# A change to a kernel

A Trainium2 kernel in Tile. Each change is traced through the code before it is run; then its result is given, and at the end why.

## The inputs

From the reference program:

~~~python
D_MODEL = 1024
BATCH = 1
SEQ = 128
DEPTH = 2
DEC_BATCH = 1
DEC_SEQ = 1024
PAST_LEN = 128
GRID_W = 64
HEAD_DIM = 64
N_ATT_HEADS = 4
ATT_WIDTH = N_ATT_HEADS * 2 * HEAD_DIM
N_FOURIER_GROUPS = 4
FOURIER_GROUP_DIM = 64
FOURIER_WIDTH = N_FOURIER_GROUPS * FOURIER_GROUP_DIM
N_GMLP_HEADS = 4
GMLP_HEAD_DIM = 64
GMLP_WIDTH = N_GMLP_HEADS * GMLP_HEAD_DIM
CHUNK = 128
MIX_WIDTH = ATT_WIDTH + FOURIER_WIDTH + GMLP_WIDTH
IN_WIDTH = 4 * ATT_WIDTH + 2 * FOURIER_WIDTH + 3 * GMLP_WIDTH
ROPE_THETA = 10000.0
DEEPNORM_ALPHA = (2.0 * DEPTH) ** 0.25
DEEPNORM_BETA = (8.0 * DEPTH) ** -0.25
LN_EPS = 1e-5
RMS_EPS = 1e-5
BLOCK_Q = 128
kernel_name = 'hybrid_diffattn_fnet_gmlp_flow_step'
_drawn_inputs = setup_inputs
def setup_inputs(seed: int = 0) -> dict:
    key = jax.random.key(seed)
    ks = jax.random.split(key, 20)
    f32 = jnp.float32
    def nrm(k, shape, s):
        return jax.random.normal(k, shape, f32) * s
    return {
        'x_prompt': nrm(ks[0], (BATCH, SEQ, D_MODEL), 1.0),
        'x_sample': nrm(ks[1], (DEC_BATCH, DEC_SEQ, D_MODEL), 1.0),
        'c': nrm(ks[2], (DEC_BATCH, D_MODEL), 1.0),
        'cache_k': nrm(ks[3], (DEC_BATCH, DEPTH, N_ATT_HEADS, PAST_LEN, 2 * HEAD_DIM), 1.0),
        'cache_v': nrm(ks[4], (DEC_BATCH, DEPTH, N_ATT_HEADS, PAST_LEN, 2 * HEAD_DIM), 1.0),
        'c_ctx': nrm(ks[5], (D_MODEL,), 1.0),
        'w_ada': nrm(ks[6], (DEPTH, D_MODEL, 3 * D_MODEL), D_MODEL ** -0.5),
        'b_ada': nrm(ks[7], (DEPTH, 3 * D_MODEL), 0.02),
        'w_in': nrm(ks[8], (DEPTH, D_MODEL, IN_WIDTH), D_MODEL ** -0.5),
        'w_out': nrm(ks[9], (DEPTH, MIX_WIDTH, D_MODEL), DEEPNORM_BETA * MIX_WIDTH ** -0.5),
        'lam_q1': nrm(ks[10], (DEPTH, HEAD_DIM), 0.1),
        'lam_k1': nrm(ks[11], (DEPTH, HEAD_DIM), 0.1),
        'lam_q2': nrm(ks[12], (DEPTH, HEAD_DIM), 0.1),
        'lam_k2': nrm(ks[13], (DEPTH, HEAD_DIM), 0.1),
        'subln_w': 1.0 + nrm(ks[14], (DEPTH, 2 * HEAD_DIM), 0.02),
        'fourier_w': nrm(ks[15], (DEPTH, N_FOURIER_GROUPS, FOURIER_GROUP_DIM, FOURIER_GROUP_DIM), FOURIER_GROUP_DIM ** -0.5),
        'gmlp_ws': nrm(ks[16], (DEPTH, N_GMLP_HEADS, CHUNK, CHUNK), CHUNK ** -0.5),
        'gmlp_bs': nrm(ks[17], (DEPTH, N_GMLP_HEADS, CHUNK), 0.02),
        'ln_g': 1.0 + nrm(ks[18], (DEPTH, D_MODEL), 0.02),
        'ln_b': nrm(ks[19], (DEPTH, D_MODEL), 0.02),
    }
def setup_inputs(seed=0):
    import zlib
    import numpy as np
    out = dict(_drawn_inputs(seed))
    spreads = {}
    factors = {'cache_k': 6.319,
     'cache_v': 5.984,
     'lam_q1': 8.0,
     'lam_k1': 8.0,
     'lam_q2': 5.034,
     'lam_k2': 4.164,
     'subln_w': 8.0,
     'gmlp_bs': 8.0}
    for name, (base, spread) in spreads.items():
        noise = np.random.default_rng([zlib.crc32(name.encode()), seed]).standard_normal(out[name].shape)
        drawn = base * np.exp(spread * noise) if base else spread * noise
        out[name] = __import__('jax').numpy.asarray(drawn.astype(out[name].dtype))
    for name, factor in factors.items():
        out[name] = (out[name] * factor).astype(out[name].dtype)
    return out
~~~

## The kernel

This version passes the check below. Parts that the changes do not touch are left out, as marked.

~~~python
import math
from contextlib import ExitStack
import numpy as np
import concourse.bass as bass
import concourse.tile as tile
from concourse import mybir
from concourse._compat import with_exitstack
F32 = mybir.dt.float32
F32R = mybir.dt.float32r
AF = mybir.ActivationFunctionType
ALU = mybir.AluOpType
AX = mybir.AxisListType
D = 1024
L = 2
H = 4
SEQ_S = 1024
SEQ_P = 128
NT = 9
TOK = 1152
CH = 384
KT = 8
ALPHA = (2.0 * L) ** 0.25
LN_EPS = 1e-5
RMS_EPS = 1e-5
LAM_INIT = [0.8 - 0.6 * math.exp(-0.3 * l) for l in range(L)]
SWAP = [k ^ 16 for k in range(32)]
PACE = 2
SHARE = [1, 1, 1, 1]
EARLY, LATE = 200, 0
MODS_POOL = (1, 5)
MHEAD = 2
MFILL = 500
START_X = (1, 2, 0, 1, 1, 1, 1, 2)
START_W = (0, 0, 1, 2, 0, 0, 0, 0)
H_POOL = ()
AFF = 3
NACT = ()
NEARLY = 6
FILL = [1500, 1500, 1700, 3000]
U_Q, U_K, U_V, U_G, U_F, U_GF, U_U, U_VM, U_GM = 0, 4, 8, 12, 16, 18, 20, 22, 24
X_TAGS = {"wr": ("wraw", "woraw", "wada", "tabr", "mr", "ba"), "z": ("zz", "sh", "gt", "vT", "gmt", "gmg", "fot", "vs", "bd", "pqp", "ws", "kc", "vc", "Pp", "modacc"), "Q": ("Q", "bdr", "wsr", "h32"),
          "sq": ("sq", "wft", "dftp", "msq", "bds", "cb")}
X_BUFS = {"wr": 2, "z": 3, "Q": 2, "sq": 3, "X": 2}
X_TAGS = {n: t for t, names in X_TAGS.items() for n in names}
def f(ap):
    return ap.bitcast(F32)
@with_exitstack
def backbone_step(ctx, tc, xs, xp, cT, w_ada, b_ada, w_in, w_out, ckT, cv, lamv, wf, wsT, bsT,
                  ln_g, ln_b, cst, rope, dft, y_s, y_p, new_k, new_v):
    nc = tc.nc
    pe, dve, act, pool, sp = nc.tensor, nc.vector, nc.scalar, nc.gpsimd, nc.sync
    cp = ctx.enter_context(tc.tile_pool(name="cp", bufs=1))
    hp = ctx.enter_context(tc.tile_pool(name="hp", bufs=1))
    wp = ctx.enter_context(tc.tile_pool(name="wp", bufs=3))
    bp = ctx.enter_context(tc.tile_pool(name="bp", bufs=1))
    st = ctx.enter_context(tc.tile_pool(name="st", bufs=4))
    ps = ctx.enter_context(tc.tile_pool(name="ps", bufs=1, space=bass.MemoryType.PSUM))
    dr = ctx.enter_context(tc.tile_pool(name="dr", bufs=1, space=bass.MemoryType.DRAM))
    def psS(shape=(128, 3, 512), name="S"):
        return ps.tile(list(shape), F32, name=name, tag="S", bufs=2)
    def psM(shape=(128, 512), name="mm"):
        return ps.tile(list(shape), F32, name=name, tag="mm", bufs=2)
    def tW(shape, name="w", dt=F32R):
        return wp.tile(list(shape), dt, name=name, tag="W", bufs=3)
    def tX(shape, name="x", dt=F32):
        tag = X_TAGS.get(name, "X")
        return wp.tile(list(shape), dt, name=name, tag=tag, bufs=X_BUFS[tag])
    def tB(tag, shape, name, dt=F32R):
        return bp.tile(list(shape), dt, name=name, tag=tag, bufs=2)
    def tR(shape=(128, TOK), name="r", dt=F32):
        return bp.tile(list(shape), dt, name=name, tag="R", bufs=3)
    def tP(shape=(128, TOK), name="p", dt=F32):
        return bp.tile(list(shape), dt, name=name, tag="P", bufs=3)
    def tA(shape=(128, 2, NT, 256), name="a", dt=F32R):
        return bp.tile(list(shape), dt, name=name, tag="A", bufs=1)
    def small(shape, name, bufs=3, dt=F32):
        return st.tile(list(shape), dt, name=name, tag=name, bufs=bufs)
    cs = cp.tile([128, 256], F32, name="cs")
    sp.dma_start(cs, cst[:, 0:256])
    ident, onesm = cs[:, 0:128], cs[:, 128:256]
    rp = cp.tile([128, 2, SEQ_S], F32, name="rp")
    epsr = cp.tile([128, 1], F32, name="epsr")
    halfn = cp.tile([128, 1], F32, name="halfn")
    dve.memset(epsr, RMS_EPS)
    dve.memset(halfn, -0.5)
    sel2 = cp.tile([128, 2, 2], F32, name="sel2")
# ... lines 87 to 89 left out
    csil = cp.tile([128, KT, 2], F32, name="csil")
    cb = tX([128, 34], "cb")
    modT = [cp.tile([128, 2, KT, 2], F32, name=f"modT{l}") for l in range(L)]
    gate_d = dr.tile([L, 2, D], F32, name="gate_d")
    x1_d = [dr.tile([128, D], F32, name=f"x1_{t}") for t in range(NT)]
    mix_d = [dr.tile([128, NT, 6, 128], F32, name=f"mix_{l}") for l in range(L)]
    neglam = cp.tile([128, L], F32, name="neglam")
    subs = cp.tile([128, L], F32, name="subs")
    def silu_c():
        sp.dma_start(cb, cT)
        c_in = cb[:, 0:16]
        e = tX([128, KT * 2], "gt")
        t = act.activation(e, c_in, AF.Tanh, scale=0.5)
        with tc.issue_after(t.ins):
            act.preload_act_table_set("natural_log_exp_and_others")
        dve.tensor_scalar(e, e, 0.5, 0.5, op0=ALU.mult, op1=ALU.add)
        c2 = csil.rearrange("p k c -> p (k c)")
        dve.tensor_tensor(c2, c_in, e, op=ALU.mult)
    def small_consts():
        lt = tB("K", [128, 512], "lamt", F32)
        sp.dma_start(lt, lamv.partition_broadcast(128))
        pr = tB("V", [128, 256], "lamp", F32)
        dve.tensor_tensor(pr, lt[:, 0:256], lt[:, 256:512], op=ALU.mult)
        s = tX([128, 4], "gt")
        dve.tensor_reduce(s, pr.rearrange("p (a d) -> p a d", a=4), axis=AX.X, op=ALU.add)
        act.activation(s, s, AF.Exp)
        for l in range(L):
            dve.scalar_tensor_tensor(neglam[:, l:l + 1], s[:, L + l:L + l + 1], -LAM_INIT[l], s[:, l:l + 1],
                                     op0=ALU.add, op1=ALU.subtract)
            dve.tensor_scalar(subs[:, l:l + 1], cb[:, 32 + l:33 + l], -0.5 * (1.0 - LAM_INIT[l]), None, op0=ALU.mult)
    def mods_bias(l, part):
        ba = tX([2, D], "ba")
        sp.dma_start(ba, b_ada[l, part * D:(part + 1) * D].partition_broadcast(2))
        return ba
    def mods_finish(l, part, acc, ba):
        for n in range(2):
            dve.tensor_tensor(ba[:, n * 512:(n + 1) * 512], acc[n], ba[:, n * 512:(n + 1) * 512], op=ALU.add)
        if part == 2:
            sp.dma_start(gate_d[l], ba)
            return
        pt = psM((128, KT, 2), "modt")
        for kt in range(KT):
            pe.transpose(pt[:, kt, :], ba[:, kt * 128:(kt + 1) * 128], ident[0:2, 0:2])
        if part == 1:
            dve.tensor_scalar(modT[l][:, 1], pt, 1.0, None, op0=ALU.add)
        else:
            dve.tensor_copy(modT[l][:, 0], pt)
    def mods(l, part):
        acc = [tX([128, D], "macc") for _ in range(2)]
        for kt in range(KT):
            w = tX([128, D], "wada")
            sp.dma_start(w, w_ada[l, kt * 128:(kt + 1) * 128, part * D:(part + 1) * D])
            for c in range(2):
                k = csil[:, kt, c:c + 1]
                if kt == 0:
                    dve.tensor_scalar(acc[c], w, k, None, op0=ALU.mult)
                elif c == 1 and kt in MODS_POOL:
                    act.activation(w, w, AF.Copy, scale=k)
                    pool.tensor_tensor(acc[c], acc[c], w, op=ALU.add)
                else:
                    dve.scalar_tensor_tensor(acc[c], w, k, acc[c], op0=ALU.mult, op1=ALU.add)
            yield 1000
        ba = mods_bias(l, part)
        mres = psS((2, 2, 512), "mres")
        for n in range(2):
            for c in range(2):
                pe.matmul(mres[:, n], lhsT=sel2[:, c], rhs=acc[c][:, n * 512:(n + 1) * 512], start=c == 0, stop=c == 1)
        mods_finish(l, part, [mres[:, n] for n in range(2)], ba)
        yield 1000
    def norm_stats(src):
        bs = small([128, 2, 6], "bns")
        for i in range(2):
            dve.bn_stats(bs[:, i], src[:, i * 512:(i + 1) * 512])
        mv = small([128, 2], "mv")
        dve.bn_aggr(mv, bs)
        rs = small([128, 2], "rs")
        dve.tensor_scalar(rs[:, 0:1], mv[:, 1:2], LN_EPS, None, op0=ALU.add)
        pool.tensor_tensor(rs[:, 1:2], rs[:, 0:1], halfn, op=ALU.pow)
        return mv[:, 0:1], rs[:, 1:2]
    def normalize(dst, src, on_act=False):
        mu, rstd = norm_stats(src)
        if on_act:
            nb = small([128, 1], "nb")
            dve.scalar_tensor_tensor(nb, mu, -1.0, rstd, op0=ALU.mult, op1=ALU.mult)
            act.activation(dst, src, AF.Identity, bias=nb, scale=rstd)
        else:
            dve.tensor_scalar(dst, src, mu, rstd, op0=ALU.subtract, op1=ALU.mult)
    def load_x0(t):
        if t in (5, 6, 8):
            xn = tX((128, D), "x0") if t == 5 else tB("K" if t == 6 else "V", (128, D), "x0", F32)
        else:
            xn = (tR if t % 2 else tP)((128, D), "x0")
        sp.dma_start(xn, xp if t == 8 else xs[t * 128:(t + 1) * 128])
        return xn
    Hc = {}
    def new_h():
        for c in range(3):
            Hc[c] = hp.tile([128, 2, KT, CH], F32R, name=f"H{c}", tag=f"H{c}", bufs=1)
    def make_h(l, t, xn):
        cnd = 1 if t == 8 else 0
        c, o = t // 3, (t % 3) * 128
        for half in range(2):
            ks = slice(half * 4, half * 4 + 4)
            h32 = tX([128, 4, 128], "h32")
            pt = psS((128, 4, 128), "xt")
            for j in range(4):
                kt = half * 4 + j
                pe.transpose(pt[:, j, :], xn[:, kt * 128:(kt + 1) * 128], ident)
            for j in range(4):
                kt = half * 4 + j
                sc, sh = modT[l][:, 1, kt, cnd:cnd + 1], modT[l][:, 0, kt, cnd:cnd + 1]
                if half == 0 or l:
                    act.activation(h32[:, j], pt[:, j], AF.Identity, bias=sh, scale=sc)
                else:
                    dve.tensor_scalar(h32[:, j], pt[:, j], sc, sh, op0=ALU.mult, op1=ALU.add)
            hi, lo = Hc[c][:, 0, ks, o:o + 128], Hc[c][:, 1, ks, o:o + 128]
            act.activation(hi, h32, AF.Copy)
            pool.tensor_tensor(lo, h32, f(hi), op=ALU.subtract)
    def make_h_pair(l, c, kp, xs3):
        h32 = tX([128, 2, CH], "h32")
        if c == 1 and kp % 2 == 0:
            pts = [psM((128, CH), "xt") for _ in range(2)]
        else:
            pt = psS((128, 2, 512), "xt")
            pts = [pt[:, 0, :CH], pt[:, 1, :CH]]
        for j in range(2):
            kt = 2 * kp + j
            pt = pts[j]
            for i, xn in enumerate(xs3):
                pe.transpose(pt[:, i * 128:(i + 1) * 128], xn[:, kt * 128:(kt + 1) * 128], ident)
            for cnd, sl in ((0, slice(0, 256 if c == 2 else CH)), (1, slice(256, CH))):
                if cnd == 0 or c == 2:
                    sc, sh = modT[l][:, 1, kt, cnd:cnd + 1], modT[l][:, 0, kt, cnd:cnd + 1]
                    if j and c >= AFF:
                        dve.tensor_scalar(h32[:, j, sl], pt[:, sl], sc, sh, op0=ALU.mult, op1=ALU.add)
                    else:
                        act.activation(h32[:, j, sl], pt[:, sl], AF.Identity, bias=sh, scale=sc)
        ks = slice(2 * kp, 2 * kp + 2)
        hi, lo = Hc[c][:, 0, ks], Hc[c][:, 1, ks]
        act.activation(hi, h32, AF.Copy)
        (pool if c * 4 + kp in H_POOL else dve).tensor_tensor(lo, h32, f(hi), op=ALU.subtract)
    def start(proj):
        raw = [hp.tile([128, 3, KT, 256], F32, name="wa", tag=f"H{c}", bufs=1) for c in (1, 2)]
        raw.append(tA((128, 2, KT, 256), "wa", F32))
        raw = [r[:, i] for r in raw for i in range(r.shape[1])]
        xn = []
        Hc[0] = hp.tile([128, 2, KT, CH], F32R, name="H0", tag="H0", bufs=1)
        z = psS(name="z")
        def project(q):
            for kt in (2 * q, 2 * q + 1):
                for i in range(3):
                    for n, (a, b) in enumerate(((0, 0), (0, 1), (1, 0))):
                        pe.matmul(z[:, i, :CH], lhsT=proj.w[i][:, a, kt, :], rhs=Hc[0][:, b, kt, :],
                                  start=kt == 0 and n == 0, stop=kt == KT - 1 and n == 2)
        for q in range(4):
            cols = slice(q * 256, q * 256 + 256)
            for part in (1, 0):
                b = 2 * q + 1 - part
                w = raw[b]
# ... lines 249 to 251 left out
                for _ in range(START_X[b]):
                    xn.append(load_x0(len(xn)))
                    if len(xn) <= NEARLY:
                        normalize(xn[-1], xn[-1], on_act=len(xn) in NACT)
                for _ in range(START_W[b]):
                    proj.load_to(proj.loaded, "wraw2" if proj.loaded else "wraw")
                acc = psM((2, 256), "macc")
                for kt in range(KT):
                    pe.matmul(acc, lhsT=csil[:, kt, :], rhs=w[:, kt], start=kt == 0, stop=kt == KT - 1)
                sb = tX([2, 256], "modacc")
                act.activation(sb, acc, AF.Copy)
                pt = psM((128, 2, 2), "modt")
                for j in range(2):
                    pe.transpose(pt[:, j], sb[:, j * 128:(j + 1) * 128], ident[0:2, 0:2])
                bias = cb[:, 16 + part * KT + 2 * q:18 + part * KT + 2 * q].unsqueeze(2).to_broadcast([128, 2, 2])
                dve.scalar_tensor_tensor(modT[0][:, part, 2 * q:2 * q + 2], pt, float(part), bias,
                                         op0=ALU.add, op1=ALU.add)
            make_h_pair(0, 0, q, xn[:3])
            if q:
                project(q - 1)
                proj.units[q - 1].begin()
        project(3)
        sp.dma_start(rp, rope)
        for c in (1, 2):
            Hc[c] = hp.tile([128, 2, KT, CH], F32R, name=f"H{c}", tag=f"H{c}", bufs=1)
        late = []
        for i in range(NEARLY, 6):
            normalize(xn[i], xn[i], on_act=i + 1 in NACT)
        for kp in range(4):
            make_h_pair(0, 1, kp, xn[3:6])
            if kp < 3:
                late.append(proj.units[kp].chunk(0, z[:, kp, :CH]))
        for g in late:
            if g:
                g()
        for _ in proj.gen(range(0, 3), together=True, chunks=(1,)):
            pass
        for i in range(max(NEARLY, 6), 9):
            normalize(xn[i], xn[i], on_act=i + 1 in NACT)
        for kp in range(4):
            make_h_pair(0, 2, kp, xn[6:9])
    def load_unit(l, u, hi, lo, eng=pool, name="wraw"):
        raw = tX([128, KT, 128], name)
        sp.dma_start(raw, w_in[l, u].rearrange("p (k m) -> p k m", k=KT))
        act.activation(hi, raw, AF.Copy)
        eng.tensor_tensor(lo, raw, f(hi), op=ALU.subtract)
    def load_w128(l, u, name="wraw"):
        w = tW([128, 2, KT, 128], "w128")
        load_unit(l, u, w[:, 0], w[:, 1], name=name)
        return w
    def load_w256(l, u):
        whi, wlo = tW([128, KT, 256], "whi"), tW([128, KT, 256], "wlo")
        for j in range(2):
            load_unit(l, u + j, whi[:, :, j * 128:(j + 1) * 128], wlo[:, :, j * 128:(j + 1) * 128], dve if j else pool)
        return whi, wlo
    def mm_dims(w, c, late=None):
        z = psM((128, CH), "z")
        n = 0
        for kt in range(KT):
            for a, b in ((0, 0), (0, 1), (1, 0)):
                pe.matmul(z, lhsT=w[:, a, kt, :], rhs=Hc[c][:, b, kt, :], start=n == 0, stop=n == 23)
                n += 1
            if kt == 3 and late:
                late()
            yield 486
        return z
    def mm_tok(w, ts):
        z = psM((128, len(ts), 256), "zt")
        for i, t in enumerate(ts):
            c, o = t // 3, (t % 3) * 128
            n = 0
            for kt in range(KT):
                for a in range(2):
                    pe.matmul(z[:, i, :], lhsT=Hc[c][:, a, kt, o:o + 128],
                              rhs=w[0][:, kt, :], start=n == 0, stop=False)
                    n += 1
                yield 218
            for kt in range(KT):
                pe.matmul(z[:, i, :], lhsT=Hc[c][:, 0, kt, o:o + 128],
                          rhs=w[1][:, kt, :], start=False, stop=kt == KT - 1)
                if kt % 2:
                    yield 218
        return z
    def silu_to(dst, z, tmp):
        act.activation(tmp, z, AF.Exp, scale=-1.0)
        act.activation(tmp, tmp, AF.Ln, bias=1.0)
        act.activation(tmp, tmp, AF.Exp, scale=-1.0)
        dve.tensor_tensor(dst, z, tmp, op=ALU.mult)
    def rotate(z, c, scale, dst, prompt):
        n = CH if c < 2 else 256
        zz = tX([128, CH], "zz")
        sh = tX([128, CH], "sh")
        act.activation(zz, z, AF.Copy, scale=scale)
        if c == 2:
# ... lines 346 to 353 left out
    def split_k(K, sl, src):
        for m, a, b in ((0, 0, 64), (1, 64, 0)):
            act.activation(K[a:a + 64, m, sl], src[a:a + 64], AF.Copy)
            pool.tensor_tensor(K[b:b + 64, m, sl], src[a:a + 64], f(K[a:a + 64, m, sl]), op=ALU.subtract)
    res = {}
    class KUnit:
        def __init__(self, l, h):
            self.u = (l, U_K + h)
            self.l, self.h = l, h
        def begin(self):
            K = self.K = tB("K", [128, 2, TOK], "K")
            kp = self.kp = small([128, 128], "kp", 2)
            kc = tX([128, 128], "kc")
            sp.dma_start(kc, ckT[self.l, self.h])
            split_k(K, slice(SEQ_S, TOK), kc)
            res["k", self.l, self.h] = K, kp
        def chunk(self, c, z):
            r = rotate(z, c, 1.0, None, self.kp)
            split_k(self.K, slice(c * CH, c * CH + r.shape[1]), r)
            if c == 2:
                sp.dma_start(new_k[self.l, self.h], self.kp)
    class QUnit:
        def __init__(self, l, h):
            self.u = (l, U_Q + h)
            self.key = ("q", l, h)
        def begin(self):
            self.r, self.p = tR(name="qr"), small([128, 128], "qp", 2)
            res[self.key] = self.r, self.p
        def chunk(self, c, z):
            rotate(z, c, 0.125, self.r, self.p)
    class VUnit:
        def __init__(self, l, h):
            self.u = (l, U_V + h)
            self.l, self.h = l, h
        def begin(self):
            V = self.V = tB("V", [128, 2, NT, 128], "V")
            self.vp = small([128, 128], "vp", 2)
            vc = tX([128, 128], "vc")
            sp.dma_start(vc, cv[self.l, self.h])
            act.activation(V[:, 0, 8], vc, AF.Copy)
            pool.tensor_tensor(V[:, 1, 8], vc, f(V[:, 0, 8]), op=ALU.subtract)
            res["v", self.l, self.h] = V, self.vp
        def chunk(self, c, z):
            vT = tX([128, CH], "vT")
            act.activation(vT, z, AF.Copy)
            return lambda: self.turn(c, vT)
        def turn(self, c, vT):
            V = self.V
            pt = psM((128, 3, 128), "vt")
            for j in range(3):
                pe.transpose(pt[:, j], vT[:, j * 128:(j + 1) * 128], ident)
            n = 3 if c < 2 else 2
            sl = slice(3 * c, 3 * c + n)
            act.activation(V[:, 0, sl], pt[:, :n], AF.Copy)
            if c == 2:
                act.activation(self.vp, pt[:, 2], AF.Copy)
                sp.dma_start(new_v[self.l, self.h], self.vp)
            dve.tensor_tensor(V[:, 1, sl], pt[:, :n], f(V[:, 0, sl]), op=ALU.subtract)
    class GUnit:
        def __init__(self, l, u, key):
            self.u = (l, u)
            self.key = key
        def begin(self):
            self.gs = res[self.key] = tR(name="gs")
        def chunk(self, c, z):
            silu_to(self.gs[:, c * CH:(c + 1) * CH], z, tX([128, CH], "gt"))
    finished = set()
    class Units:
        def __init__(self, units):
            self.units, self.w, self.loaded = units, {}, 0
        def load_to(self, i, name="wraw"):
            while self.loaded <= min(i, len(self.units) - 1):
                self.w[self.loaded] = load_w128(*self.units[self.loaded].u, name)
                self.loaded += 1
        def gen(self, which, together=False, chunks=(0, 1, 2)):
            late = None
            for g in ([which] if together else [[i] for i in which]):
                self.load_to(g[-1])
                if chunks[0] == 0:
                    for i in g:
                        self.units[i].begin()
                for c in chunks:
                    for i in g:
                        z = yield from mm_dims(self.w[i], c, late)
                        with tc.high_priority(offset=LATE):
                            late = self.units[i].chunk(c, z)
                        if c == chunks[0] and i == g[0]:
                            self.load_to(g[-1] + 1)
                        yield 0
                for i in g if chunks[-1] == 2 else ():
                    del self.w[i]
                    finished.add(self.units[i].u)
            if late:
                late()
    class Stream:
        def __init__(self, *gens):
            self.gens, self.debt = list(gens), 0.0
        def fill(self, ns):
            self.debt += ns
            while self.gens and self.debt > 0:
                try:
                    self.debt -= next(self.gens[0])
                except StopIteration:
                    self.gens.pop(0)
            if not self.gens:
                self.debt = 0.0
        def until(self, *units):
            while self.gens and not finished.issuperset(units):
                self.debt = 0.0
                self.fill(1)
        def drain(self):
            self.fill(float("inf"))
            self.debt = 0.0
    def softmax_diff(l, p1, p2, zz, name):
        rz = small([128, 2], "rz")
        dve.reciprocal(rz, zz)
        pool.tensor_scalar(p2, p2, rz[:, 1:2], neglam[:, l:l + 1], op0=ALU.mult, op1=ALU.mult)
        return dve.scalar_tensor_tensor(p1, p1, rz[:, 0:1], p2, op0=ALU.mult, op1=ALU.add)
    def square_o(o, n):
        sq = tX([128, 256], "sq")
        act.activation(sq[:, :n], o, AF.Square)
        return sq
    def finish_o(l, o, ms, sq, n, gs, sl):
        pe.matmul(ms, lhsT=onesm, rhs=sq[:, :n], start=True, stop=True)
        dve.scalar_tensor_tensor(gs[:, sl], o, subs[:, l:l + 1], gs[:, sl], op0=ALU.mult, op1=ALU.mult)
        m = tX([128, 256], "msq")[:, :n]
        act.activation(m, ms, AF.Identity, bias=epsr)
        act.activation(sq[:, :n], m, AF.Ln)
        act.activation(sq[:, :n], sq[:, :n], AF.Exp, scale=-0.5)
        pool.tensor_tensor(m, m, sq[:, :n], op=ALU.mult)
        pool.tensor_tensor(m, m, sq[:, :n], op=ALU.mult)
        pool.tensor_tensor(gs[:, sl], gs[:, sl], sq[:, :n], op=ALU.mult)
        dve.scalar_tensor_tensor(gs[:, sl], m, 3.0, gs[:, sl], op0=ALU.subtract, op1=ALU.mult)
    class Head:
        def __init__(self, l, h):
            self.l, self.h = l, h
            (self.K, self.kp), (self.qr, self.qp) = (res.pop((n, l, h)) for n in "kq")
        def begin_values(self):
            (self.V, self.vp), self.gs = (res.pop((n, self.l, self.h)) for n in "vg")
        def pack(self, p):
            qr, qs = self.qr, slice(p * 256, p * 256 + 256)
            Q = self.Q = tX([128, 3, 256], "Q", F32R)
            act.activation(Q[0:64, 0], qr[0:64, qs], AF.Copy)
            act.activation(Q[64:128, 0], qr[0:64, qs], AF.Copy)
            act.activation(Q[64:128, 1], qr[64:128, qs], AF.Copy)
            act.activation(Q[0:64, 1], qr[64:128, qs], AF.Copy)
            pool.tensor_tensor(Q[0:64, 2], qr[0:64, qs], f(Q[0:64, 0]), op=ALU.subtract)
            pool.tensor_tensor(Q[64:128, 2], qr[64:128, qs], f(Q[64:128, 1]), op=ALU.subtract)
            return Q
        def score(self, Q, i, m, zz):
            S, K = psS(), self.K
# ... lines 505 to 514 left out
            P = tP(name="P")
# ... lines 516 to 518 left out
        def transpose(self, i, a):
            if i % 2 == 0:
                self.A = tA()
            T = psS((128, 3, 4, 128), "T")
            ql = slice((i % 2) * 128, (i % 2) * 128 + 128)
            for kt in range(NT):
                pe.transpose(T[:, kt // 3, kt % 3, :], a[:, kt * 128:(kt + 1) * 128], ident)
            hi = self.A[:, 0, :, ql].rearrange("p (c k) q -> p c k q", c=3)
            lo = self.A[:, 1, :, ql].rearrange("p (c k) q -> p c k q", c=3)
            act.activation(hi, T[:, :, 0:3], AF.Copy)
            dve.tensor_tensor(lo, T[:, :, 0:3], f(hi), op=ALU.subtract)
        def values(self, p):
            pv = psS((128, 2, 256), "pv")
            for kt in range(NT):
                for e, (a, b) in enumerate(((0, 0), (0, 1), (1, 0))):
                    pe.matmul(pv[:, 0, :], lhsT=self.V[:, a, kt, :], rhs=self.A[:, b, kt, :],
                              start=kt == 0 and e == 0, stop=kt == 8 and e == 2)
            sq = square_o(pv[:, 0], 256)
            return lambda: finish_o(self.l, pv[:, 0], pv[:, 1], sq, 256, self.gs, slice(p * 256, (p + 1) * 256))
        def store(self):
            sp.dma_start(mix_d[self.l][:, :, self.h, :], self.gs.rearrange("p (t k) -> p t k", t=NT))
        def prompt(self):
# ... lines 541 to 543 left out
            P = tX([128, 2, 128], "Pp")
            for m in range(2):
                S = psM((128, 128), "sp")
# ... lines 547 to 563 left out
    def attention(l, fill):
# ... lines 565 to 568 left out
        for n in range(8 * H + 2):
            h, i = min(n // 8, H - 1), n % 8
            if n < 8 * H:
# ... lines 572 to 575 left out
                if i % 2 == 0:
                    Q = Qn
# ... lines 578 to 622 left out
    TG = [[0, 1], [2, 3], [4, 5], [6, 7], [8]]
# ... lines 624 to 637 left out
    def local_vm(l):
        vm = res["vm", l] = tB("K", [128, NT, 256], "vm", F32)
        w = load_w256(l, U_VM)
        for ts in TG:
# ... lines 642 to 651 left out
            dve.tensor_scalar(rs[:, :n], mv[:, :n, 1], LN_EPS, None, op0=ALU.add)
            pool.tensor_tensor(rs[:, :n], rs[:, :n], halfn.to_broadcast([128, n]), op=ALU.pow)
            yield 0
            for i in range(n):
                sl = v[:, i // H, (i % H) * 64:(i % H) * 64 + 64]
                dve.tensor_scalar(sl, sl, mv[:, i, 0:1], rs[:, i:i + 1], op0=ALU.subtract, op1=ALU.mult)
    def local_f(l):
        ff = [tX((128, 4, 256), "ff") for _ in range(2)]
        fp = small([128, 1, 256], "fp", 1)
        res["f", l] = ff, fp
        w = load_w256(l, U_F)
        for ts in TG:
            z = yield from mm_tok(w, ts)
            t = ts[0] % 4
            act.activation(fp if ts[0] == 8 else ff[ts[0] // 4][:, t:t + 2], z, AF.Copy)
    def local_gmlp(l):
        ug, vm = (res.pop((n, l)) for n in ("u", "vm"))
        bs = small([128, H], "bs", 1)
        sp.dma_start(bs, bsT[l])
        vr = tA((128, 2, NT, 256), "vr")
        for j in range(2):
            cj = slice(j * 128, (j + 1) * 128)
            ws = tX([128, 2, 128], "ws")
            sp.dma_start(ws, wsT[l, :, 2 * j:2 * j + 2])
            wsr = tX([128, 2, 2, 128], "wsr", F32R)
            split(wsr[:, 0], wsr[:, 1], ws)
            split(vr[:, 0, :, cj], vr[:, 1, :, cj], vm[:, :, cj], dve if j else pool)
            mg = tP((128, NT, 128), "mg")
            for hh in range(2):
                h = 2 * j + hh
                ch = slice(h * 64, (h + 1) * 64)
                for t0, t1 in ((0, 5), (5, 9)):
                    s = psS((128, t1 - t0, 64), "sg")
                    for n, (a, b) in enumerate(((0, 0), (0, 1), (1, 0))):
                        pe.matmul(s, lhsT=wsr[:, a, hh, :], rhs=vr[:, b, t0:t1, ch], start=n == 0, stop=n == 2)
                    dve.scalar_tensor_tensor(mg[:, t0:t1, hh * 64:(hh + 1) * 64], s, bs[:, h:h + 1],
                                             ug[:, t0:t1, ch], op0=ALU.add, op1=ALU.mult)
                    yield 400
            mt = tP((128, NT, 128), "mt")
            pt = psS((128, 3, 4, 128), "mtt")
            for t in range(NT):
                pe.transpose(pt[:, t // 3, t % 3], mg[:, t], ident)
            act.activation(mt.rearrange("p (a t) k -> p a t k", a=3), pt[:, :, 0:3], AF.Copy)
            sp.dma_start(mix_d[l][:, :, 4 + j, :], mt)
            yield 1000
    def split(hi, lo, src, eng=None):
        act.activation(hi, src, AF.Copy)
        (eng or pool).tensor_tensor(lo, src, f(hi), op=ALU.subtract)
    def fourier_weights(l, j):
        wt = tX([128, 64], "wft")
        sp.dma_start(wt, wf[l, j])
        bd = tX([128, 2, 128], "bd")
        pool.memset(bd, 0.0)
        pw = psS((128, 2, 64), "pw")
        bds = tX([128, 2, 128], "bds")
        sp.dma_start(bds, cst[:, 256:512].rearrange("p (q k) -> p q k", q=2))
        for q in range(2):
            pe.matmul(pw[:, q], lhsT=bds[:, q], rhs=wt, start=True, stop=True)
        for g in range(2):
            r = slice(64 * g, 64 * g + 64)
            dve.tensor_copy(bd[r, :, 64 * g:64 * g + 64], pw[r])
        bdr = tX([128, 2, 2, 128], "bdr", F32R)
        split(bdr[:, 0], bdr[:, 1], bd)
        return bdr
    def fourier_tables(l, eo, tab):
        for hf in range(2):
            raw = tX((128, 2, 512), "tabr")
            sp.dma_start(raw, dft[eo, hf].rearrange("p (a n) -> p a n", a=2))
            sl = slice(2 * hf, 2 * hf + 2)
            split(tab[0][:, sl], tab[1][:, sl], raw, dve if hf else pool)
    PASSES = ((0, 0), (0, 1), (1, 0))
    def local_fourier(l):
        gsf = [res.pop(("gf", l, j)) for j in range(2)]
        ff, fp = res.pop(("f", l))
        tab = {1: (tB("K", [128, 4, 512], "tabk"), tB("V", [128, 4, 512], "tabv"))}
        fourier_tables(l, 1, tab[1])
        yield 0
        bdr, fo = [], []
        for j in range(2):
            cj = slice(j * 128, (j + 1) * 128)
            w = tW((128, 4, 4, 128), "fo")
            fo.append(w)
            for eo, op in ((1, ALU.subtract), (0, ALU.add)):
                t = tX((128, 4, 128), "fot")
                dve.tensor_tensor(t, ff[0][:, :, cj], ff[1][:, :, cj], op=op)
                split(w[:, 2 * eo], w[:, 2 * eo + 1], t)
            yield 0
        ta = tA((128, 2, 4, 512), "taba")
        tab[0] = ta[:, 0], ta[:, 1]
        fourier_tables(l, 0, tab[0])
        dftp = tX((128, 256), "dftp")
        sp.dma_start(dftp, cst[:, 512:768])
        for j in range(2):
            cj = slice(j * 128, (j + 1) * 128)
            bdr = fourier_weights(l, j)
            w = fo[j]
            PQ = tW((128, 2, 2, 2, 256), "PQ")
            F = res["F", l, j] = tR(name="F")
            sp_ = psS((128, 256), "dftp")
            pe.matmul(sp_, lhsT=fp[:, 0, cj], rhs=dftp, start=True, stop=True)
            pq = tX((128, 2, 256), "pqp", F32R)
            act.activation(pq[:, 0], sp_, AF.Copy)
            dve.tensor_tensor(pq[:, 1], sp_, f(pq[:, 0]), op=ALU.subtract)
            yield 500
            e512 = small([128, 2, 2], "e512", 2, F32R)
            for eo in (1, 0):
                s = psM((128, 2, 256), "dft")
                n = 0
                for lt in range(4):
                    for a, b in PASSES:
                        pe.matmul(s, lhsT=w[:, 2 * eo + a, lt, :], rhs=tab[eo][b][:, lt, :],
                                  start=n == 0, stop=n == 11)
                        n += 1
                    yield 650
                act.activation(PQ[:, 0, :, eo, :], s, AF.Copy)
                dve.tensor_tensor(PQ[:, 1, :, eo, :], s, f(PQ[:, 0, :, eo, :]), op=ALU.subtract)
            for b in range(2):
                dve.tensor_copy(e512[:, b], f(PQ[:, b, 1, 0, 0:1]).to_broadcast([128, 2]))
                dve.memset(f(PQ[:, b, 1, 0, 0:1]), 0.0)
            uv = psS((128, 3, 512), "uv")
            for n, (a, b) in enumerate(PASSES):
                pe.matmul(uv[:, 2, 128:130], lhsT=bdr[:, a, 0], rhs=e512[:, b], start=n == 0, stop=n == 2)
            for q in range(2):
                for n, (a, b) in enumerate(PASSES):
                    pe.matmul(uv[:, q], lhsT=bdr[:, a, q], rhs=PQ[:, b, q], start=n == 0, stop=n == 2)
            n = 0
            for q in range(2):
                for a, b in PASSES:
                    pe.matmul(uv[:, 2, 0:128], lhsT=bdr[:, a, q], rhs=pq[:, b, q * 128:(q + 1) * 128],
                              start=n == 0, stop=n == 5)
                    n += 1
            yield 2500
            U = uv[:, 0].rearrange("p (e k) -> p e k", e=2)
            vs = tX((128, 2, 256), "vs")
            act.activation(vs, uv[:, 1].rearrange("p (e k) -> p e k", e=2), AF.Copy)
            act.activation(F[:, 512:513], uv[:, 2, 128:129], AF.Copy)
            act.activation(F[:, SEQ_S:], uv[:, 2, 0:128], AF.Copy)
            dve.tensor_tensor(F[:, 0:512].rearrange("p (k e) -> p e k", e=2), U, vs, op=ALU.add)
            dve.tensor_tensor(F[:, 1022:513:-2], U[:, 0, 1:], vs[:, 0, 1:], op=ALU.subtract)
            dve.tensor_tensor(F[:, 1023:512:-2], U[:, 1], vs[:, 1], op=ALU.subtract)
            (pool if j == 0 else dve).tensor_tensor(F, F, gsf[j], op=ALU.mult)
    def load_w_out(l):
        wo = {}
        def load(kt, hi, lo):
            raw = tX((128, D), "woraw")
            sp.dma_start(raw, w_out[l, kt * 128:(kt + 1) * 128, :])
            split(hi, lo, raw, dve if kt % 2 else pool)
            wo[kt] = hi, lo
        for kt, tg in ((0, "V"), (1, "K")):
            t = tB(tg, [128, 2, D], "wob")
            load(kt, t[:, 0], t[:, 1])
            yield 0
        yield "proj"
        h2 = hp.tile([128, 6, D], F32R, name="wo2", tag="H2", bufs=1)
        for i, kt in enumerate((2, 3, 6)):
            load(kt, h2[:, 2 * i], h2[:, 2 * i + 1])
            yield 0
        yield "fourier"
        t = tB("V", [128, 2, D], "wob")
        load(7, t[:, 0], t[:, 1])
        ta = tA((128, 4, D), "woa")
        for i, kt in enumerate((4, 5)):
            load(kt, ta[:, 2 * i], ta[:, 2 * i + 1])
        return wo
    MIX = (0, 1, 2, 3, 6, 7, 4, 5)
    def out_proj(l, wo):
        gate = tR((128, D), "gate")
        ln = tB("K", [128, 2, D], "ln", F32)
        lng, lnb = ln[:, 0], ln[:, 1]
        sp.dma_start(gate, gate_d[l, 0:1, :].partition_broadcast(128))
        sp.dma_start(lng, ln_g[l:l + 1].partition_broadcast(128))
        sp.dma_start(lnb, ln_b[l:l + 1].partition_broadcast(128))
        F = [res.pop(("F", l, j)) for j in range(2)]
        if l + 1 < L:
            new_h()
        for t in (0, 1, 2, 3, 4, 5, 8, 6, 7):
            mr = tX((128, 6, 128), "mr")
            sp.dma_start(mr, mix_d[l][:, t])
            x = tP((128, D), "xr")
            sp.dma_start(x, x1_d[t] if l else (xp if t == 8 else xs[t * 128:(t + 1) * 128]))
            mx = tW((128, 2, KT, 128), "mx")
            split(mx[:, 0, 0:6], mx[:, 1, 0:6], mr, dve if t == 8 else pool)
            for j in range(2):
                split(mx[:, 0, 6 + j], mx[:, 1, 6 + j], F[j][:, t * 128:(t + 1) * 128])
            r = tX((128, D), "rr")
            for n in range(2):
                z = psM((128, 512), "y")
                ns = slice(n * 512, (n + 1) * 512)
                i = 0
                for k, kt in enumerate(MIX):
                    for a, b in PASSES:
                        pe.matmul(z, lhsT=mx[:, a, k, :], rhs=wo[kt][b][:, ns], start=i == 0, stop=i == 23)
                        i += 1
                dve.tensor_tensor(r[:, ns], z, gate[:, ns], op=ALU.mult)
                dve.scalar_tensor_tensor(r[:, ns], x[:, ns], ALPHA, r[:, ns], op0=ALU.mult, op1=ALU.add)
            if t in (5, 8):
                c = 1 if t == 5 else 0
                sp.dma_start(gate, gate_d[l, c:c + 1, :].partition_broadcast(128))
            normalize(r, r, on_act=True)
            pool.tensor_tensor(r, r, lng, op=ALU.mult)
            dve.tensor_tensor(r, r, lnb, op=ALU.add)
            if l + 1 < L:
                sp.dma_start(x1_d[t], r)
                normalize(x, r, on_act=True)
                make_h(l + 1, t, x)
            else:
                sp.dma_start(y_p if t == 8 else y_s[t * 128:(t + 1) * 128], r)
    def projection(l):
        units = []
        for h in range(H):
            units += [KUnit(l, h), VUnit(l, h), QUnit(l, h), GUnit(l, U_G + h, ("g", l, h))]
        return Units(units)
    silu_c()
    proj = projection(0)
    start(proj)
    for l in range(L):
        if l:
            proj = projection(l)
        fill = Stream(proj.gen(range(0, 3), together=True, chunks=(0, 1, 2) if l else (2,)), proj.gen(range(3, 4 * H)),
                      local_vm(l), local_u(l), local_f(l))
        extra = [mods(l, 2)] + ([mods(l + 1, 0), mods(l + 1, 1)] if l + 1 < L else [])
        extra = Stream(*extra)
        with tc.manual_schedule(engines={mybir.EngineType.PE}):
            for n, (h, step) in enumerate(attention(l, fill)):
                fill.fill(FILL[h] * SHARE[step])
                if h >= MHEAD:
                    extra.fill(MFILL)
        extra.drain()
        fill.drain()
        wo = load_w_out(l)
        post = Stream(local_gmlp(l))
        fill.gens.append(Units([GUnit(l, U_GF + j, ("gf", l, j)) for j in range(2)]).gen(range(2)))
        fill.fill(1000)
        four = None
        while fill.gens:
            post.fill(700)
            fill.fill(1500)
        post.drain()
        four = Stream(local_fourier(l))
        four.drain()
        try:
            while True:
                next(wo)
        except StopIteration as e:
            wo = e.value
        out_proj(l, wo)
def _constants():
    g = np.arange
    cst = np.zeros((128, 768), np.float32)
    cst[:, 0:128] = np.eye(128)
    cst[:, 128:256] = 1.0 / 128
    a = 2 * np.pi * (np.outer(g(64), g(64)) % 64) / 64
    for i in range(2):
        s = slice(64 * i, 64 * i + 64)
        cst[s, 256 + 64 * i:320 + 64 * i] = np.cos(a)
        cst[s, 384 + 64 * i:448 + 64 * i] = -np.sin(a)
    a = 2 * np.pi * (np.outer(g(128), g(128)) % 128) / 128
    cst[:, 512:640] = np.cos(a) / math.sqrt(128 * 64)
    cst[:, 640:768] = np.sin(a) / math.sqrt(128 * 64)
    inv = (np.float32(10000.0) ** (-g(16, dtype=np.float32) / np.float32(16))).astype(np.float32)
    tok = g(SEQ_S)
    rope = np.zeros((128, 2, SEQ_S), np.float32)
    for p in range(128):
        ax, half, fr = (p % 64) // 32, (p % 32) // 16, p % 16
        pos = (tok // 64 if ax == 0 else tok % 64).astype(np.float32)
        ang = (pos * inv[fr]).astype(np.float32).astype(np.float64)
        rope[p, 0] = np.cos(ang)
        rope[p, 1] = np.sin(ang) * (1 if half else -1)
    l = g(512)[:, None]
    dft = np.zeros((2, 512, 512), np.float64)
    for eo in range(2):
        k = (2 * g(256) + eo)[None, :]
        a = 2 * np.pi * ((l * k) % 1024) / 1024
        dft[eo, :, :256] = np.cos(a) / 256
        dft[eo, :, 256:] = np.sin(a) / 256
    dft[0, :, 256] = np.where(g(512) % 2, -1.0, 1.0) / 256
    dft = dft.astype(np.float32)
    d = dft.reshape(2, 2, 2, 128, 512).transpose(0, 1, 3, 2, 4).reshape(2, 2, 128, 1024)
    return cst, rope, d
def kernel(**inputs):
    import concourse.bacc as bacc
    from concourse.bass_utils import run_bass_kernel_spmd
    a = {k: np.asarray(v) for k, v in inputs.items()}
    cst, rope, dft = _constants()
    arrays = {
        "xs": a["x_sample"][0],
        "xp": a["x_prompt"][0],
        "cT": np.concatenate([np.stack([a["c"][0], a["c_ctx"]], -1).reshape(KT, 128, 2).transpose(1, 0, 2)
                              .reshape(128, 16), a["b_ada"][0, :2 * D].reshape(16, 128).T, a["subln_w"].T], 1),
        "w_ada": a["w_ada"],
        "b_ada": a["b_ada"].reshape(L, 1, 3 * D)[:, 0],
        "w_in": a["w_in"].reshape(L, KT, 128, 26, 128).transpose(0, 3, 2, 1, 4).reshape(L, 26, 128, 1024),
        "w_out": a["w_out"],
        "ckT": a["cache_k"][0].transpose(0, 1, 3, 2),
# ... lines 946 to 957 left out
    arrays = {f"in_{k}_dram": np.ascontiguousarray(v) for k, v in arrays.items()}
    nc = bacc.Bacc("TRN2", target_bir_lowering=False, num_devices=1, dynamic_dma_scratch_size=1024)
    args = [nc.dram_tensor(k, v.shape, mybir.dt.from_np(v.dtype), kind="ExternalInput").ap()
            for k, v in arrays.items()]
    args += [nc.dram_tensor(f"out_{k}_dram", s, F32, kind="ExternalOutput").ap() for k, s in outs.items()]
    with tile.TileContext(nc, schedule_with_timeline_sim=True) as tc:
        backbone_step(tc, *args)
    r = run_bass_kernel_spmd(nc, [arrays], core_ids=[0]).results[0]
# ... lines 966 to 968 left out
~~~

## The check

Each version is built for the chip and then run in the instruction-level simulator with its race detector on. The run must end, and the outputs must be finite and agree with the reference within bounds. A version can fail by a data race, a semaphore race, a deadlock, NaN or inf, wrong values, a read of memory that it has not written, or a refusal by the build. The simulator fills memory that was never written with NaN and refuses most reads of bytes that still belong to an earlier tile. Tile gives a tile its slot at its first write; tiles of one tag take their slots in the order in which the code first writes them, while other ready work may be reordered; a deadlock over slots is found when the kernel is built. The race detector takes semaphore waits and drains, with what follows from them, as order. Queue order serves between TensorE's matmuls and transposes, except in the row-tile case below; on another engine it does not order a compute instruction's write after an earlier compute instruction's read, whatever the distance. It also counts as data races, when nothing orders them, two engines on one PSUM bank and 32-partition quadrant, reads included; two matmuls from different row tiles of one tiling mode into one bank and quadrant; and two Pool instructions in which different Q7 cores both read or both write the same 16 partitions, the cores being counted from each operand's start partition. A wait on an engine's compute instruction covers its earlier compute instructions. Most reads of SBUF or PSUM bytes last written under another tensor's name are refused, padding included.

## Change 1, to the kernel above

~~~diff
--- before.py
+++ after.py
@@ -182,9 +182,8 @@
         sp.dma_start(xn, xp if t == 8 else xs[t * 128:(t + 1) * 128])
         return xn
     Hc = {}
-    def new_h():
-        for c in range(3):
-            Hc[c] = hp.tile([128, 2, KT, CH], F32R, name=f"H{c}", tag=f"H{c}", bufs=1)
+    def new_h(c):
+        Hc[c] = hp.tile([128, 2, KT, CH], F32R, name=f"H{c}", tag=f"H{c}", bufs=1)
     def make_h(l, t, xn):
         cnd = 1 if t == 8 else 0
         c, o = t // 3, (t % 3) * 128
@@ -233,7 +232,7 @@
         raw.append(tA((128, 2, KT, 256), "wa", F32))
         raw = [r[:, i] for r in raw for i in range(r.shape[1])]
         xn = []
-        Hc[0] = hp.tile([128, 2, KT, CH], F32R, name="H0", tag="H0", bufs=1)
+        new_h(0)
         z = psS(name="z")
         def project(q):
             for kt in (2 * q, 2 * q + 1):
@@ -273,7 +272,7 @@
         project(3)
         sp.dma_start(rp, rope)
         for c in (1, 2):
-            Hc[c] = hp.tile([128, 2, KT, CH], F32R, name=f"H{c}", tag=f"H{c}", bufs=1)
+            new_h(c)
         late = []
         for i in range(NEARLY, 6):
             normalize(xn[i], xn[i], on_act=i + 1 in NACT)
@@ -720,13 +719,12 @@
             sl = slice(2 * hf, 2 * hf + 2)
             split(tab[0][:, sl], tab[1][:, sl], raw, dve if hf else pool)
     PASSES = ((0, 0), (0, 1), (1, 0))
-    def local_fourier(l):
-        gsf = [res.pop(("gf", l, j)) for j in range(2)]
+    def fourier_prepare(l):
         ff, fp = res.pop(("f", l))
         tab = {1: (tB("K", [128, 4, 512], "tabk"), tB("V", [128, 4, 512], "tabv"))}
         fourier_tables(l, 1, tab[1])
         yield 0
-        bdr, fo = [], []
+        fo, bdr = [], []
         for j in range(2):
             cj = slice(j * 128, (j + 1) * 128)
             w = tW((128, 4, 4, 128), "fo")
@@ -734,17 +732,24 @@
             for eo, op in ((1, ALU.subtract), (0, ALU.add)):
                 t = tX((128, 4, 128), "fot")
                 dve.tensor_tensor(t, ff[0][:, :, cj], ff[1][:, :, cj], op=op)
-                split(w[:, 2 * eo], w[:, 2 * eo + 1], t)
+                split(w[:, 2 * eo], w[:, 2 * eo + 1], t, pool if eo else dve)
+            yield 0
+        for j in range(2):
+            bdr.append(fourier_weights(l, j))
             yield 0
         ta = tA((128, 2, 4, 512), "taba")
         tab[0] = ta[:, 0], ta[:, 1]
         fourier_tables(l, 0, tab[0])
+        res["four", l] = fo, bdr, tab, fp
+        yield 0
+    def local_fourier(l):
+        gsf = [res.pop(("gf", l, j)) for j in range(2)]
+        fo, bdr, tab, fp = res.pop(("four", l))
         dftp = tX((128, 256), "dftp")
         sp.dma_start(dftp, cst[:, 512:768])
         for j in range(2):
             cj = slice(j * 128, (j + 1) * 128)
-            bdr = fourier_weights(l, j)
-            w = fo[j]
+            w, bd = fo[j], bdr[j]
             PQ = tW((128, 2, 2, 2, 256), "PQ")
             F = res["F", l, j] = tR(name="F")
             sp_ = psS((128, 256), "dftp")
@@ -769,17 +774,17 @@
                 dve.tensor_copy(e512[:, b], f(PQ[:, b, 1, 0, 0:1]).to_broadcast([128, 2]))
                 dve.memset(f(PQ[:, b, 1, 0, 0:1]), 0.0)
             uv = psS((128, 3, 512), "uv")
-            for n, (a, b) in enumerate(PASSES):
-                pe.matmul(uv[:, 2, 128:130], lhsT=bdr[:, a, 0], rhs=e512[:, b], start=n == 0, stop=n == 2)
-            for q in range(2):
-                for n, (a, b) in enumerate(PASSES):
-                    pe.matmul(uv[:, q], lhsT=bdr[:, a, q], rhs=PQ[:, b, q], start=n == 0, stop=n == 2)
             n = 0
             for q in range(2):
                 for a, b in PASSES:
-                    pe.matmul(uv[:, 2, 0:128], lhsT=bdr[:, a, q], rhs=pq[:, b, q * 128:(q + 1) * 128],
+                    pe.matmul(uv[:, 2, 0:128], lhsT=bd[:, a, q], rhs=pq[:, b, q * 128:(q + 1) * 128],
                               start=n == 0, stop=n == 5)
                     n += 1
+            for n, (a, b) in enumerate(PASSES):
+                pe.matmul(uv[:, 2, 128:130], lhsT=bd[:, a, 0], rhs=e512[:, b], start=n == 0, stop=n == 2)
+            for q in range(2):
+                for n, (a, b) in enumerate(PASSES):
+                    pe.matmul(uv[:, q], lhsT=bd[:, a, q], rhs=PQ[:, b, q], start=n == 0, stop=n == 2)
             yield 2500
             U = uv[:, 0].rearrange("p (e k) -> p e k", e=2)
             vs = tX((128, 2, 256), "vs")
@@ -789,7 +794,7 @@
             dve.tensor_tensor(F[:, 0:512].rearrange("p (k e) -> p e k", e=2), U, vs, op=ALU.add)
             dve.tensor_tensor(F[:, 1022:513:-2], U[:, 0, 1:], vs[:, 0, 1:], op=ALU.subtract)
             dve.tensor_tensor(F[:, 1023:512:-2], U[:, 1], vs[:, 1], op=ALU.subtract)
-            (pool if j == 0 else dve).tensor_tensor(F, F, gsf[j], op=ALU.mult)
+            dve.tensor_tensor(F, F, gsf[j], op=ALU.mult)
     def load_w_out(l):
         wo = {}
         def load(kt, hi, lo):
@@ -797,24 +802,24 @@
             sp.dma_start(raw, w_out[l, kt * 128:(kt + 1) * 128, :])
             split(hi, lo, raw, dve if kt % 2 else pool)
             wo[kt] = hi, lo
-        for kt, tg in ((0, "V"), (1, "K")):
+        for kt, tg in ((0, "V"), (1, "K"), (7, "V")):
             t = tB(tg, [128, 2, D], "wob")
             load(kt, t[:, 0], t[:, 1])
-            yield 0
-        yield "proj"
         h2 = hp.tile([128, 6, D], F32R, name="wo2", tag="H2", bufs=1)
         for i, kt in enumerate((2, 3, 6)):
             load(kt, h2[:, 2 * i], h2[:, 2 * i + 1])
-            yield 0
-        yield "fourier"
-        t = tB("V", [128, 2, D], "wob")
-        load(7, t[:, 0], t[:, 1])
         ta = tA((128, 4, D), "woa")
         for i, kt in enumerate((4, 5)):
             load(kt, ta[:, 2 * i], ta[:, 2 * i + 1])
         return wo
     MIX = (0, 1, 2, 3, 6, 7, 4, 5)
-    def out_proj(l, wo):
+    def load_mix(l, t, first=False):
+        mr = tX((128, 6, 128), "mr0" if first else "mr")
+        sp.dma_start(mr, mix_d[l][:, t])
+        mx = hp.tile([128, 2, KT, 128], F32R, name="mx0", tag="H1", bufs=1) if first else tW((128, 2, KT, 128), "mx")
+        split(mx[:, 0, 0:6], mx[:, 1, 0:6], mr, dve if t == 8 else pool)
+        return mx
+    def out_proj(l, wo, mx):
         gate = tR((128, D), "gate")
         ln = tB("K", [128, 2, D], "ln", F32)
         lng, lnb = ln[:, 0], ln[:, 1]
@@ -822,15 +827,11 @@
         sp.dma_start(lng, ln_g[l:l + 1].partition_broadcast(128))
         sp.dma_start(lnb, ln_b[l:l + 1].partition_broadcast(128))
         F = [res.pop(("F", l, j)) for j in range(2)]
-        if l + 1 < L:
-            new_h()
         for t in (0, 1, 2, 3, 4, 5, 8, 6, 7):
-            mr = tX((128, 6, 128), "mr")
-            sp.dma_start(mr, mix_d[l][:, t])
+            if t:
+                mx = load_mix(l, t)
             x = tP((128, D), "xr")
             sp.dma_start(x, x1_d[t] if l else (xp if t == 8 else xs[t * 128:(t + 1) * 128]))
-            mx = tW((128, 2, KT, 128), "mx")
-            split(mx[:, 0, 0:6], mx[:, 1, 0:6], mr, dve if t == 8 else pool)
             for j in range(2):
                 split(mx[:, 0, 6 + j], mx[:, 1, 6 + j], F[j][:, t * 128:(t + 1) * 128])
             r = tX((128, D), "rr")
@@ -853,6 +854,8 @@
             if l + 1 < L:
                 sp.dma_start(x1_d[t], r)
                 normalize(x, r, on_act=True)
+                if t // 3 not in Hc:
+                    new_h(t // 3)
                 make_h(l + 1, t, x)
             else:
                 sp.dma_start(y_p if t == 8 else y_s[t * 128:(t + 1) * 128], r)
@@ -878,23 +881,16 @@
                     extra.fill(MFILL)
         extra.drain()
         fill.drain()
-        wo = load_w_out(l)
-        post = Stream(local_gmlp(l))
+        post = Stream(local_gmlp(l), fourier_prepare(l))
         fill.gens.append(Units([GUnit(l, U_GF + j, ("gf", l, j)) for j in range(2)]).gen(range(2)))
         fill.fill(1000)
-        four = None
         while fill.gens:
             post.fill(700)
             fill.fill(1500)
         post.drain()
-        four = Stream(local_fourier(l))
-        four.drain()
-        try:
-            while True:
-                next(wo)
-        except StopIteration as e:
-            wo = e.value
-        out_proj(l, wo)
+        Hc.clear()
+        Stream(local_fourier(l)).drain()
+        out_proj(l, load_w_out(l), load_mix(l, 0, first=True))
 def _constants():
     g = np.arange
     cst = np.zeros((128, 768), np.float32)
~~~

### Trace

1. Hunks in order.
- `new_h(c)` makes one `H{c}` tile; `start` calls it for 0 and for 1, 2.
- `local_fourier` is split. `fourier_prepare` makes `tabk`/`tabv` (K, V), two `fo` (W), two `bdr` (Q) and `taba` (A).
- The residual of `fo` for `eo == 0` moves to DVE.
- In `uv`, the 0:128 group of bank 2 now comes before the 128:130 group.
- `F*gsf` is always on DVE.
- `load_w_out` loses its yields, and kt 7 moves forward.
- `load_mix` is new: tile 0 uses `mr0` (tag X) and `mx0` (tag H1).
- `out_proj` makes H tiles lazily. The driver streams prepare after gmlp, clears `Hc`, then calls the rest.

2. `new_h` in `start`. `new_h(0)` replaces the identical `hp.tile(... tag="H0")`. `new_h(c)` for 1, 2 still comes after the `wa` tiles of H1/H2, whose last readers are the `acc` matmuls. Shape and order are unchanged.

3. When is prepare emitted? GF costs 8*486 = 3888 per chunk, six chunks, 23328 in all, at 1500 a trip. The gmlp stream costs 4*400+1000 = 2600 per j, 5200 in all, at 700 a trip, so it ends near trip eight. Every yield of prepare is 0, so `debt` does not fall and prepare is then emitted whole. By then GF has received about 1000+7*1500 = 11500, which is near the end of unit 0 (11664).

4. W slots: could four tiles want three? `w128[0]`, `w128[1]`, `fo[0]` and `fo[1]` are first written in that order. If unit 0 still has matmuls to come, `fo[1]` waits for them. Those matmuls need only `w128[0]`, `Hc`, and `z` in tag mm, none of which waits on `fo`. Other ready work may pass, so there is no cycle. `PQ` of j=0 then takes `w128[1]`'s slot after unit 1. `PQ` of j=1 takes the next slot freed: `fo[0]` and the first `PQ` both end with j=0. Sizes: `fo` is 4*4*128*4 = 8192 B, equal to `w128`.

5. Q tag, two slots: `wsr` j=0, `wsr` j=1, `bdr[0]`, `bdr[1]`. gmlp precedes prepare in the same Stream, so both `wsr` tiles have all readers emitted. Nothing between prepare and the end of `local_fourier` writes tag Q. The next user is `h32` in `make_h`, after the `uv` matmuls have read `bdr[1]`. It closes.

6. K, V, A. `vm` (K) is read for the last time by gmlp's `split(vr...)`, before `tabk`. The heads' K and V tiles belong to an attention whose code is over. `vr` (A) is read by the `sg` matmuls before `taba` is first written; `woa` comes after the `dft` matmuls that read `taba`. The placement of `u` is in the omitted `local_u`; whatever it is, `res.pop` in gmlp brings its readers ahead of prepare.

7. Tags z, sq and wr. `fot`, `bd` and `gt` each live briefly, and each reader follows at once. `wft`/`bds` for both j come before `dftp`, so dropping the old `dftp`-first order lengthens nothing. `tabr` shares wr with `wraw`; `split` reads it immediately.

8. PSUM in prepare: `pw` is a tag S tile read by `dve.tensor_copy`, while GF holds tag mm only. gmlp's S tiles are consumed within its own steps. Can an open `mm_dims` group be disturbed? `z` is in an mm slot, in another bank from S, so the start of `pw` clears no bits of it.

9. Reordered `uv`, bank 2. The 0:128 group runs six matmuls, n == 0 to n == 5, and closes. Then 128:130 starts: by the Trainium skill's PSUM page, a first matmul's flag clears bits over the bank and leaves the data. The 0:128 sum takes no further accumulation, so the cleared bits harm nothing. The two column ranges are disjoint. `act.activation(F[:, SEQ_S:], uv[:, 2, 0:128], ...)` reads finished data. `uv[:, 0]` and `uv[:, 1]` are other banks. `bd[:, a, q]` is `bdr[j]`, indexed as before, and the passes match.

10. Operands on new engines. `split(..., dve)` with an F32R residual is SBUF to SBUF at partition 0, a legal Vector operation. `F*gsf` on DVE writes in place elementwise, with matching partitions. R slots: gf0, gf1 and F0 fill three; F1's first write waits for F0's product, which is emitted earlier. This resolves before j=1.

11. `load_w_out`: no yield remains, in it or in `load`, so it is an ordinary function and `return wo` gives a dict. Keys are 0, 1, 7, 2, 3, 6, 4, 5, covering `MIX`. V holds wob0 and wob7; K holds wob1 and later `ln`, two each. `wo2` on H2 waits for the GF matmuls of the old H2, all emitted before.

12. `load_mix(l, 0, first=True)`. `mr0` is absent from `X_TAGS`, hence tag X with two buffers. It takes 6*128*4 = 3072 B, under `ff`'s 4096. Both `ff` tiles were last read by the `fot` subtract and add. `mix_d[l][:, 0]` is read after the stores of heads, prompt and `mt` in code; `mix_d` is a pool tile, so the DRAM dependency is tracked. `mx0` needs 8192 B of H1's 24576. Planes 0:6 are written by the split, 6 and 7 by the `F[j]` splits, before the matmuls read k = 0..7. No byte is read unwritten.

13. H tiles across `out_proj`, l = 0. `Hc.clear()` follows `post.drain()` and the GF stream; `local_fourier` uses no `Hc`. t=0 makes H0, t=1 and 2 reuse it. t=3 makes H1, whose slot `mx0` frees after the t=0 matmuls. t=8 makes H2 while `wo2` is still needed by t=6 and t=7: is that a deadlock?

14. Following it: t=8's first write into H2 waits for the t=7 matmuls. Both `h32` slots may be held by t=8, and both S slots by t=6's transposes. The t=7 matmuls need `mx` (W) and `y` (mm), and the DVE instructions after them need `xr` (P) and `rr` (X). `xr` of t=8 is freed once its transposes drain into the two `h32` tiles; t=6's is freed by transposes into the two S slots. `rr` and `y` do not depend on H2. So t=7's matmuls run, `wo2` is released and the chain proceeds. t=6 and 7 then find 2 in `Hc`.

15. Layer 1: `Hc` has 0, 1 and 2 for projections and `mm_tok`. After GF it is cleared; `mx0` and `wo2` take H1 and H2 again, and `out_proj` makes no H. `res["four", l]` is set before `local_fourier` pops it, because `post.drain()` comes first.

16. Weighing: no step reached a failure. The riskiest new access is `mx0` in H1 followed by H1's reuse at t=3; it closes because `mx0`'s last readers, the t=0 matmuls, come before `new_h(1)`. Tight slots in W and H2 all wait on work that does not depend on them. The forecast is a pass.

Verdict before the run: it passes the check (chance of passing: 88 in 100).

### Result

The version passed the check.

## Why change 1 passed

A near version deadlocked:

~~~text
DeadlockException: Deadlock detected!
Tile xr_6566 (needed by I-6567, InstDMACopy from kernel.py::835) is waiting for a slot of tag 'P' of pool 'bp' (bufs=3); all of that tag's slots are held by xr_6220, xr_6336, xr_6451.
Tile woraw_6086 (needed by I-6087, InstDMACopy from kernel.py::802) is waiting for a slot of tag 'wr' of pool 'wp' (bufs=2); all of that tag's slots are held by woraw_6072, woraw_6079.
Tile wo2_6071 (needed by I-6074, InstActivation from kernel.py::698) is waiting for a slot of tag 'H2' of pool 'hp' (bufs=1); all of that tag's slots are held by H2_479.
[cut]
~~~

From that version to this one (the hunks that bear on the fault; 3 others are left out):

~~~diff
--- before.py
+++ after.py
@@ -856,5 +855,5 @@
                 sp.dma_start(x1_d[t], r)
                 normalize(x, r, on_act=True)
-                if t % 3 == 0:
+                if t // 3 not in Hc:
                     new_h(t // 3)
                 make_h(l + 1, t, x)
@@ -891,13 +889,7 @@
             fill.fill(1500)
         post.drain()
-        four = local_fourier(l)
-        for n, _ in enumerate(four):
-            if n == W_AT:
-                mx = load_mix(l, 0, first=True)
-            if n >= W_AT:
-                wo.update(next(w_out_parts, {}))
-        for w in w_out_parts:
-            wo.update(w)
-        out_proj(l, wo, mx)
+        Hc.clear()
+        Stream(local_fourier(l)).drain()
+        out_proj(l, load_w_out(l), load_mix(l, 0, first=True))
 def _constants():
     g = np.arange
~~~

The place most easily broken is tag `H2`, one slot. Layer 0's `H2` tile, then `wo2`, then layer 1's `H2` must pass through it in that order. `out_proj` handles tiles in the order 0, 1, 2, 3, 4, 5, 8, 6, 7, so the third tile group is entered at t=8.

Here `Hc.clear()` drops the old tiles once the GF projections are emitted, and `if t // 3 not in Hc:` makes a fresh `H2` at t=8. The old tile's last readers thus precede `wo2`.

The near version never cleared `Hc` and tested `if t % 3 == 0:`. 8 % 3 is 2, so `make_h` at t=8 wrote the old tile, and only t=6 would have made a new one. The old tile could not be released until t=8's output was ready, which needs the matmuls on `wo2`, which needs that slot. The message shows `wo2_6071` waiting for tag `H2`, held by `H2_479`. The queues on `woraw` and `xr` are likely its consequence.

Both lines are needed: without the clear, every index is already in `Hc`. The rule, that a one-slot tag passes on only after all accesses to its holder, comes from the message and the Tile slot behaviour.

On a chip. No chip run of this version is shown, and a pass in the simulator leaves that open.

The trace in hindsight. The forecast was right, and the cause agrees. Step 13 decided it: it places `Hc.clear()` after the last projection and has t=8 make `H2`; step 14 follows the `wo2` chain through t=7. Recounted: 8*486 = 3888, 23328 in six chunks, 11664 per unit, 5200 for gmlp and so prepare in trip eight, 11500 reached by then, 8192 B for `fo` and `mx0`, 3072 B for `mr0`.

Step 16 ranks `mx0` in H1 as riskiest, while the near version's message names `H2`; that is a ranking. Step 6 rested partly on the omitted `local_u`. The pass settles the slot doubts of steps 4, 6 and 14 for the build.

To carry over. When tiles of a one-slot tag are made lazily while another tile borrows the slot, walk the real loop order, find the first trip of each group, and check that no stale handle is written after the borrower.
